# A change to a kernel

A Trainium2 kernel in raw Bass. Each change is traced through the code before it is run; then its result is given, and at the end why.

## The inputs

From the reference program:

~~~python
D_MODEL = 1024
BATCH = 1
SEQ = 256
DEPTH = 1
N_MEM = 256
HEAD_DIM = 64
FOX_HEADS = D_MODEL // HEAD_DIM
FOX_W = FOX_HEADS * HEAD_DIM
SB_HEADS = D_MODEL // HEAD_DIM
SB_W = SB_HEADS * HEAD_DIM
LRU_W = D_MODEL
LRU_BLOCKS = D_MODEL // HEAD_DIM
LRU_BW = LRU_W // LRU_BLOCKS
LRU_CONV = 4
LRU_C = 8.0
MEM_HEADS = 4
MEM_HD = D_MODEL // MEM_HEADS
MEM_W = MEM_HEADS * MEM_HD
N_BRANCH = 4
BRANCH_W = D_MODEL
D_FF = ((8 * D_MODEL // 3 + 255) // 256) * 256
FFN_CONV = 3
Q_BLOCK = 128
EPS = 1e-6
N_IN = 3 * FOX_W + FOX_HEADS + 2 * LRU_W + 3 * SB_W + MEM_W + N_BRANCH * D_MODEL
DEPTH_2 = 2
GRID_W = 64
CTX_LEN = 256
N_HEADS = 8
N_KV_HEADS = 2
HEAD_DIM_2 = 128
Q_PER_KV = N_HEADS // N_KV_HEADS
ROPE_THETA = 10000.0
GLA_HEADS = 4
GLA_DK = D_MODEL // 2 // GLA_HEADS
GLA_DV = D_MODEL // GLA_HEADS
GLA_RANK = 16
GLA_TAU = 16.0
GLA_CHUNK = 64
CONV_CH = D_MODEL
CONV_WIDTH = 31
D_FF_2 = -(-8 * D_MODEL // (3 * 256)) * 256
ALPHA = (2.0 * DEPTH_2) ** 0.25
def setup_inputs(seed=0):
    out = dict(first_inputs(seed))
    for name, value in second_inputs(seed + 1).items():
        if name != "x":
            out[name + "_2"] = value
    return out
def setup_inputs(seed=0):
    import zlib
    import numpy as np
    out = dict(_drawn_inputs(seed))
    spreads = {}
    factors = {'attn_norm_g': 6.676,
     'mem_norm_g': 8.0,
     'fox_q_norm_g': 8.0,
     'fox_k_norm_g': 8.0,
     'lru_conv_b': 5.65,
     'lru_b_a': 8.0,
     'lru_b_x': 8.0,
     'mem_q_norm_g': 8.0,
     'mem_k_norm_g': 8.0,
     'b_gate': 8.0,
     'ffn_norm_g': 4.93,
     'ffn_conv_b': 8.0,
     'ctx_2': 8.0,
     'c_ctx_2': 8.0,
     'b_ada_2': 6.706,
     'q_norm_2': 8.0,
     'k_norm_2': 8.0,
     'w_att_o_2': 7.4,
     'gla_w_a2_2': 8.0,
     'gla_b_a_2': 8.0,
     'gla_norm_2': 8.0,
     'conv_b_dw_2': 8.0,
     'conv_ln_g_2': 8.0,
     'conv_ln_b_2': 8.0}
    for name, (base, spread) in spreads.items():
        noise = np.random.default_rng([zlib.crc32(name.encode()), seed]).standard_normal(out[name].shape)
        drawn = base * np.exp(spread * noise) if base else spread * noise
        out[name] = jnp.asarray(drawn.astype(out[name].dtype))
    for name, factor in factors.items():
        out[name] = (out[name] * factor).astype(out[name].dtype)
    return out
~~~

## The kernel

This version passes the check below. Parts that the changes do not touch are left out, as marked.

~~~python
from contextlib import ExitStack
import numpy as np
import concourse.bass as bass
from concourse import mybir
F32 = mybir.dt.float32
BF16 = mybir.dt.bfloat16
U32 = mybir.dt.uint32
ALU = mybir.AluOpType
ACT = mybir.ActivationFunctionType
AX = mybir.AxisListType.X
P = 128
D = 1024
KC = D // P
S = 256
T2 = 2 * S
CTX = slice(0, S)
XS = slice(S, T2)
D_FF = 2816
FT = D_FF // P
LAYERS = 2
EPS = 1e-6
ALPHA = (2.0 * LAYERS) ** 0.25
NEG = -2.0 ** 100
SLOTS = 8
# ... lines 25 to 30 left out
ACT_SET_SIGMOID = 2
# ... lines 32 to 39 stand in the diff
    return 0 if kind == "ln_mixer" else first_column(layer)
# ... lines 41 to 60 left out
    at, out = 0, {}
# ... lines 62 to 82 left out
class Tally:
    def __init__(self, nc, ctx, counted):
        self.nc, self.ctx, self.counted = nc, ctx, counted
        self.primed = set(counted.get("primed", {}))
        self.sems, self.seen = {}, {}
    def sem(self, name):
        if name not in self.sems:
# ... lines 90 to 97 stand in the diff
        self.attends = not kind.endswith("_first")
        self.projects = not kind.endswith("_last")
        self.now = plan[number - 1][2] if kind.endswith("_last") else turn
        self.next = 0 if kind.endswith("_first") else turn + 1
    def start(self, name):
        counts = self.tally.counted.get(name, {})
        base = int(name in self.tally.primed) + sum(self.plan[p][2] * n for p, n in counts.items() if p < self.number)
        return self.turn * counts.get(self.number, 0) + base
    def unit(self, name):
        return 16 if name.startswith("loaded") else 1
    def done(self, name, k=0):
        return self.tally.sem(name), (self.start(name) + (k + 1)) * self.unit(name)
    def before(self, name, k=0):
        if self.number == min(self.tally.counted.get(name, {self.number: 0})):
            self.tally.seen.setdefault("primed", {})[name] = 1
        return self.tally.sem(name), (self.start(name) + k) * self.unit(name)
    def earlier(self, name, k):
        counts = self.tally.counted.get(name, {})
        n = int(name in self.tally.primed) + sum(self.plan[p][2] * n for p, n in counts.items() if p < self.number)
        return self.tally.sem(name), max(1, n - k)
    def so_far(self, name):
# ... lines 119 to 126 stand in the diff
    with ExitStack() as ctx:
        tally = Tally(nc, ctx, counted)
        def sb(name, *shape):
            return ctx.enter_context(nc.sbuf_tensor(name, [P, *shape], F32))
        X = sb("X", KC, T2)
        H = sb("H", KC, T2)
        YG = sb("YG", 3 * KC * T2)
        MX = sb("MX", KC, T2)
        SQ = sb("SQ", KC, T2)
        WORK = sb("WORK", 6144)
        PR = sb("PR", N_PARAMS)
        CN = sb("CN", N_CONSTS)
# ... lines 139 to 146 stand in the diff
        Y1 = [YG[:, n * KC * S:(n + 1) * KC * S].rearrange("p (c t) -> p c t", c=KC) for n in range(4)]
        Y2 = [YG[:, n * KC * T2:(n + 1) * KC * T2].rearrange("p (c t) -> p c t", c=KC) for n in range(3)]
        G = YG[:, 0:FT * T2].rearrange("p (c t) -> p c t", c=FT)
        SQF = SQ[:, :, :].rearrange("p c t -> p (c t)")
        MXF = MX[:, :, :].rearrange("p c t -> p (c t)")
# ... lines 152 to 155 left out
        def work(at, *shape):
            n = int(np.prod(shape))
            v = WORK[:, at:at + n]
            if len(shape) == 2:
                v = v.rearrange("p (a b) -> p a b", a=shape[0])
            return v
# ... lines 162 to 180 left out
        block = ctx.enter_context(nc.Block())
        def run(engine, bodies, prologue=None, ahead=(), heads=None):
            for number, (kind, layer, turns, _) in enumerate(plan):
                if number and (kind, layer) not in ahead:
                    engine.wait_ge(tally.sem("phase_done"), WORKERS * number)
                if kind == "lru_in":
                    engine.wait_ge(tally.sem("late_inputs"), 48)
                if kind == "stick":
                    engine.wait_ge(tally.sem("strict_cast"), 1)
                if prologue is not None:
# ... lines 191 to 199 stand in the diff
                            body(Step(tally, plan, number, turn))
                engine.drain().then_inc(tally.sem("phase_done"), 1)
        def soft_max(dve, s, k, logits, segments):
            dve.wait_ge(*s.done("logits", k))
# ... lines 204 to 291 left out
        dist = work(3072, 2, T2)
        eq, ek = work(4096, T2), work(4608, T2)
# ... lines 294 to 308 left out
        conv_sg = work(1024, T2)
# ... lines 310 to 318 stand in the diff
        att_ks = [SQF[:, 1024:1536], work(2048, T2)]
# ... lines 320 to 328 left out
        up_s = work(0, 2, T2)
        up_c = work(1024, 2, T2)
# ... lines 331 to 335 left out
        EVEN, ODD = slice(0, KC, 2), slice(1, KC, 2)
        t_sum = [MXF[:, i * KC * P:(i + 1) * KC * P].rearrange("p (c t) -> p c t", c=KC // 2) for i in range(4)]
# ... lines 338 to 343 stand in the diff
            sp.dma_start(PR[:, lam], params[:, lam]).then_inc(tally.sem("lam_loaded"), 16)
            for h in range(2):
                sp.dma_start(X[:, 4 * h:4 * h + 4, XS], x_in[:, 4 * h:4 * h + 4, :]).then_inc(tally.sem(f"x_loaded{h}"), 16)
# ... lines 347 to 357 left out
                        sp.wait_ge(tally.sem("unit"), last_use[slot])
# ... lines 359 to 371 left out
                            sp.wait_ge(tally.sem("unit"), turn * n + (first - n + u + 1))
# ... lines 373 to 381 left out
        def _(pe):
# ... lines 383 to 419 left out
                m.then_inc(tally.sem("mem_variance"), 1)
# ... lines 421 to 429 stand in the diff
                    pe.wait_ge(*s.before(f"taken_out{k}"))
# ... lines 431 to 568 left out
            def up(s):
                cols = slice(S if s.plan[s.number][0] == "up1" else first_column(s.layer), T2)
                for j in range(2):
                    pe.wait_ge(*s.before(f"hidden{j}"))
                    for u in range(2):
                        if j == 0 and u == 0:
                            pe.wait_ge(*s.done("loaded0"))
                            for c in range(KC):
# ... lines 577 to 589 stand in the diff
                acc = [bank[3 * j][:, 0:n] for j in range(2)]
                top = [bank[3 * j + 1][:, 0:n] for j in range(2)]
                cross = [bank[3 * j + 2][:, 0:n] for j in range(2)]
                def product(out, w, b, first=False):
                    for c in range(KC // 2):
                        m = pe.matmul(out, w[:, c, :], b[:, c, :], start=first and c == 0, stop=c == KC // 2 - 1,
                                      skip_group_check=not first)
# ... lines 597 to 603 stand in the diff
                            normalised(s, c, c0)
# ... lines 605 to 608 left out
                pe.wait_ge(tally.sem("t_summed"), 4 * s.layer + 4)
# ... lines 610 to 631 left out
            def down(s):
                c0 = S if s.plan[s.number][0] == "down1" else first_column(s.layer)
                cols = slice(0, S) if s.plan[s.number][0] == "down1" else slice(c0, T2)
                for j in range(2):
                    pe.wait_ge(*s.before(f"added{j}"))
                    for q in range(3):
# ... lines 638 to 643 stand in the diff
                pe.wait_ge(*s.earlier("affine", (KC - 1 - c) * (2 if c0 == 0 else 1)))
            def layernorm(s):
                c0 = norm_column(s.plan[s.number][0], s.layer)
                kind = s.plan[s.number][0]
# ... lines 648 to 740 left out
            def gla(s):
# ... lines 742 to 746 left out
                for d in range(2):
                    m = pe.matmul(bank[4 + d][:, :], W[0][0:48, d, :], glr[0:48, :], start=True, stop=True)
# ... lines 749 to 755 stand in the diff
                        pe.wait_ge(*s.before("v_taken"))
# ... lines 757 to 816 left out
                for e in range(2):
                    pe.wait_ge(*s.done("r_taken", e))
                    es = slice(e * P, (e + 1) * P)
                    for c in active:
# ... lines 821 to 825 left out
                        if c != orderb[0]:
# ... lines 827 to 833 stand in the diff
                cols = slice(first_column(s.layer), T2)
# ... lines 835 to 843 left out
            run(pe, {"prepare": prepare, "fox": fox, "lru_in": lru_in,
                     "stick": stick,
                     "memory": memory, "merge1": merge1, "out1": out_tiles, "norm_ffn1": norm_ffn1, "up1": up,
# ... lines 847 to 853 stand in the diff
        def _(act):
# ... lines 855 to 860 left out
            def rsqrt(s, out_ap, mean_ap, tmp, factor=1.0, name="rstd", eps=EPS):
                act.activation(tmp, mean_ap, ACT.Ln, bias=eps).then_inc(*s.tick("act"))
                fence(s)
                act.activation(out_ap, tmp, ACT.Exp, scale=-0.5, bias=float(np.log(factor)))\
                   .then_inc(*s.tick(name))
# ... lines 866 to 877 left out
            def square_mem(c):
                act.wait_ge(tally.sem("mem_loaded"), 16)
                act.activation(SQ[:, c, CTX], MX[:, c, CTX], ACT.Square).then_inc(tally.sem("mem_squared"), 1)
            def mem_rstd():
                act.wait_ge(tally.sem("mem_variance"), 1)
                act.activation(tile_sum[:, CTX], bank[3][:, 0:S], ACT.Ln, bias=EPS).then_inc(tally.sem("mem_rstd"), 1)
# ... lines 884 to 890 stand in the diff
                act.activation(e, y, ACT.Abs).then_inc(*s.tick("act"))
# ... lines 892 to 898 stand in the diff
                    act.wait_ge(*s.before("variance"))
                act.activation(sq2[:, j, 0:width], bank[j][:, 0:width], ACT.Square).then_inc(*s.tick("qk_squared"))
# ... lines 901 to 1006 left out
            def norm_ffn1(s):
                for c in range(KC):
                    act.activation(SQ[:, c, XS], X[:, c, XS], ACT.Square).then_inc(*s.tick("squared"))
                act.wait_ge(*s.done("variance"))
                rsqrt(s, work(0, S), bank[0][:, 0:S], work(512, S))
            def up1(s):
# ... lines 1013 to 1019 stand in the diff
                    act.wait_ge(*s.before(f"{freed}{j}"))
                    act.activation(held[j][:, i, 0:n], bank[3 * j][:, 0:n], ACT.Copy).then_inc(*s.tick(f"{made}_held{j}"))
                def gate(j, half, made):
                    act.wait_ge(*s.done(f"{made}{j}"))
# ... lines 1024 to 1030 left out
                for j in range(2):
# ... lines 1032 to 1037 stand in the diff
            def layernorm(s, dest, scale, shift):
# ... lines 1039 to 1101 left out
            def gla(s):
# ... lines 1103 to 1156 left out
                for u in range(2):
                    act.wait_ge(*s.done("unit", 5 + u))
# ... lines 1159 to 1167 stand in the diff
                act.wait_ge(*s.before("glu"))
                act.activation(conv_sg[:, 0:n], bank[1][:, 0:n], ACT.Sigmoid).then_inc(*s.tick("glu_sig"))
                for b in range(2):
                    act.wait_ge(*s.done("unit", 2 + 2 * b))
                    act.wait_ge(*s.before(f"mixed{b}"))
                    act.activation(sg2[:, b, 0:n], bank[2 + 2 * b][:, 0:n], ACT.Sigmoid).then_inc(*s.tick(f"gate{b}"))
            bodies = {"prepare": prepare, "fox": fox, "lru_in": lru_in,
# ... lines 1175 to 1181 stand in the diff
                    "conv": ACT_SET_SIGMOID, "conv_norm": ACT_SET_LN_EXP, "post_mixer": ACT_SET_LN_EXP,
# ... lines 1183 to 1185 left out
        def _(dve):
            def link(s, instruction):
                instruction.then_inc(*s.tick("dve"))
                dve.wait_ge(*s.so_far("dve"))
            def prepare(s):
# ... lines 1191 to 1214 left out
# ... lines 1215 to 1221 stand in the diff
                for c in range(KC):
# ... lines 1223 to 1225 left out
                dve.wait_ge(tally.sem("mem_normed"), 1)
# ... lines 1227 to 1233 stand in the diff
                for k, rows in enumerate((slice(64, FW), slice(0, FW - 64))):
# ... lines 1235 to 1349 left out
                    o.then_inc(*s.tick("q_taken"))
# ... lines 1351 to 1369 stand in the diff
                    dve.wait_ge(*s.done("unit", 2 * n + 1))
                    dve.wait_ge(*s.done(f"gate{n}"))
# ... lines 1372 to 1375 left out
                    else:
                        link(s, dve.tensor_tensor(sg[:, n, 0:w], sg[:, n, 0:w], bank[2 * n + 1][:, 0:w], ALU.mult))
# ... lines 1378 to 1385 stand in the diff
                c0 = first_column(s.layer)
# ... lines 1387 to 1393 left out
            def out1(s):
                for u in range(4):
# ... lines 1396 to 1416 stand in the diff
                    o = dve.tensor_scalar(up_s[:, 0, part * S:(part + 1) * S], b[:, part * S - c0:(part + 1) * S - c0],
# ... lines 1418 to 1430 left out
            def down2(s):
# ... lines 1432 to 1442 stand in the diff
                    g = bank[2 * j]
# ... lines 1444 to 1451 left out
                    dve.wait_ge(*s.done(f"gate_sig{j}"))
                    link(s, dve.tensor_tensor(c[:, 0:S], c[:, 0:S], up_s[:, j, 0:S], ALU.mult))
# ... lines 1454 to 1462 stand in the diff
                t = [v[:, :, 0:n] for v in t_sum]
                b11, b12, b21, b22 = (H[:, rows, cols] for rows in (EVEN, ODD) for cols in (left, right))
                made = tally.sem("t_summed")
                dve.tensor_tensor(t[0], b11, b12, ALU.subtract).then_inc(made, 1)
                dve.wait_ge(made, 4 * layer + 1)
                dve.scalar_tensor_tensor(t[1], t[0], -1.0, b22, ALU.mult, ALU.subtract).then_inc(made, 1)
                dve.tensor_tensor(t[2], b22, b12, ALU.subtract).then_inc(made, 1)
# ... lines 1470 to 1475 stand in the diff
                def sum_weights(j):
                    a, b = W[j], W[2 + j]
                    made = f"w_summed{j}"
                    dve.wait_ge(*s.done(f"loaded{j}"))
# ... lines 1480 to 1491 left out
                def corner(j):
                    dve.wait_ge(*s.done("unit", j))
                    dve.wait_ge(*s.done(f"v3_held{j}"))
                    add(held[j][:, 3, 0:n], held[j][:, 2, 0:n], bank[3 * j + 2][:, 0:n]).then_inc(*s.tick(f"corner_taken{j}"))
                def gated(j, half):
                    c = up_c[:, j, half * n:(half + 1) * n]
# ... lines 1498 to 1508 stand in the diff
                def right_hidden(j):
                    c = gated(j, 1)
                    dve.wait_ge(*s.done(f"corner_taken{j}"))
                    dve.scalar_tensor_tensor(G[:, s.turn * 2 + j, c0 + n:T2], c, -1.0, held[j][:, 3, 0:n], ALU.mult, ALU.mult)\
                       .then_inc(*s.tick(f"hidden{j}"))
                for j in range(2):
                    sum_weights(j)
# ... lines 1516 to 1531 stand in the diff
                link(s, o)
            def layernorm(s):
# ... lines 1534 to 1591 left out
            def gla(s):
# ... lines 1593 to 1675 left out
                silu(0)
# ... lines 1677 to 1683 stand in the diff
                link(s, o)
# ... lines 1685 to 1723 left out
            run(dve, {"prepare": prepare, "fox": fox, "lru_in": lru_in,
                      "stick": stick, "memory": memory, "merge1": merge1, "out1": out1, "norm_ffn1": norm_ffn1,
# ... lines 1726 to 1732 stand in the diff
            for name in sorted(tally.primed):
                pool.nop().then_inc(tally.sem(name), 1)
            number = {kind: n for n, (kind, layer, _, _) in reversed(list(enumerate(plan)))}
# ... lines 1736 to 1746 stand in the diff
def unit(w, col, width=P):
    rows = w.shape[0]
    out = np.zeros((P, KC, P), np.float32)
    out[:, 0:rows // P, :] = w[:, col:col + P].reshape(rows // P, P, P).transpose(1, 0, 2)
    return out.reshape(P, KC * P)
def weight_stream(a):
# ... lines 1753 to 1778 left out
    for l in range(LAYERS):
# ... lines 1780 to 1782 left out
        glu, gate = r + 1024, r + 1024 + 2048
# ... lines 1784 to 1796 left out
        out += [unit(w, gate + 2 * D + i * P) for i in range(8)]
# ... lines 1798 to 1804 stand in the diff
# ... lines 1805 to 1812 left out
    for at in (0, 32, 64, 96):
# ... lines 1814 to 1838 left out
    def put(name, block, at=0):
        block = np.asarray(block, np.float32)
# ... lines 1841 to 1863 left out
    half = P // 2
# ... lines 1865 to 1868 left out
    cols = np.arange(T2)
# ... lines 1870 to 1872 left out
    rows = np.arange(P)[:, None] % 64
# ... lines 1874 to 1880 left out
def kernel(**inputs):
# ... lines 1882 to 1889 left out
    def build(counted):
        nc = bacc.Bacc("TRN2", target_bir_lowering=False, num_devices=1)
        ins = {k: nc.dram_tensor(k, v.shape, F32, kind="ExternalInput").ap() for k, v in arrays.items()}
        out = nc.dram_tensor("out", (P, KC, S), F32, kind="ExternalOutput").ap()
        return nc, program(nc, out=out, counted=counted, **ins)
    _, counted = build({})
    _, counted = build(counted)
    nc, _ = build(counted)
# ... lines 1898 to 1900 left out
~~~

## The check

Each version is built for the chip and then run in the instruction-level simulator with its race detector on. The run must end, and the outputs must be finite and agree with the reference within bounds. A version can fail by a data race, a semaphore race, a deadlock, NaN or inf, wrong values, a read of memory that it has not written, or a refusal by the build. The simulator fills memory that was never written with NaN and refuses most reads of bytes that still belong to an earlier tile.

## Change 1, to the kernel above

~~~diff
--- before.py
+++ after.py
@@ -32,8 +32,17 @@
 ACT_SET_LN_EXP = 6
 WORKERS = 3
 ADA_TILES = 48
-ADA_SLOTS = 2
-ADA_MERGE, ADA_UP, ADA_DOWN = 6, 2, 6
+ADA_SLOTS = 6
+ADA_TURNS = {"merge1": (8, 0, 6), "out1": (2, 0, 3), "up1": (11, 0, 2), "before_down1": (1, 2, 4), "down1": (4, 0, 4)}
+def ada_plan():
+    first, loads, kept, out, slots = 0, [0] * ADA_SLOTS, 0, {}, []
+    for name, (turns, slot, count) in ADA_TURNS.items():
+        out[name] = (first, list(loads), kept, slot, count)
+        slots += list(range(slot, slot + count)) * turns
+        loads = [n + (turns if slot <= u < slot + count else 0) for u, n in enumerate(loads)]
+        first, kept = first + turns * count, kept + turns
+    return out, slots, kept
+ADA_AT, ADA_SLOT_OF, ADA_KEPT = ada_plan()
 def first_column(layer):
     return 0 if layer < LAYERS - 1 else S
 def norm_column(kind, layer):
@@ -90,8 +99,9 @@
             self.sems[name] = self.ctx.enter_context(self.nc.semaphore(name))
         return self.sems[name]
 class Step:
-    def __init__(self, tally, plan, number, turn):
+    def __init__(self, tally, plan, number, turn, counting=True):
         self.tally, self.plan, self.number, self.turn = tally, plan, number, turn
+        self.counting = counting
         self.made = {}
         self.layer = plan[number][1]
         kind = plan[number][0]
@@ -119,8 +129,9 @@
         return self.tally.sem(name), self.start(name) + self.made.get(name, 0)
     def tick(self, name):
         self.made[name] = self.made.get(name, 0) + 1
-        row = self.tally.seen.setdefault(name, {})
-        row[self.number] = row.get(self.number, 0) + 1
+        if self.counting:
+            row = self.tally.seen.setdefault(name, {})
+            row[self.number] = row.get(self.number, 0) + 1
         return self.tally.sem(name), self.unit(name)
 def program(nc, params, consts, stream, ada, cond, x_in, mem_in, ctx_in, out, counted):
     plan = phases()
@@ -139,8 +150,9 @@
         slots = sb("W", SLOTS, KC, P)
         W = [slots[:, u] for u in range(SLOTS)]
         small = sb("small", 64)
-        MODS = [sb(f"MOD{l}", ADA_TILES, 2) for l in range(LAYERS)]
-        ada_sums = sb("ada_sums", ADA_MERGE, 2)
+        MOD = sb("MOD", LAYERS * ADA_TILES, 2)
+        MODS = [MOD[:, l * ADA_TILES:(l + 1) * ADA_TILES, :] for l in range(LAYERS)]
+        ada_sums = sb("ada_sums", ADA_SLOTS, 2)
         tile_sum = sb("tile_sum", T2)
         lru_c = sb("lru_c", KC)
         bank = [ctx.enter_context(nc.psum_tensor(f"bank{b}", [P, 512], F32)) for b in range(8)]
@@ -191,9 +203,15 @@
                     prologue(kind)
                 if heads is not None and kind in heads:
                     heads[kind](layer)
-                body = bodies.get(kind.removesuffix("_first").removesuffix("_last"))
+                body = bodies.get((kind, layer), bodies.get(kind.removesuffix("_first").removesuffix("_last")))
                 if body is not None:
-                    if turns == 1:
+                    if isinstance(body, tuple):
+                        begin, middle, end = body
+                        begin(Step(tally, plan, number, 0, counting=False))
+                        with engine.Fori(0, turns - 1) as turn:
+                            middle(Step(tally, plan, number, turn), Step(tally, plan, number, turn + 1))
+                        end(Step(tally, plan, number, turns - 1, counting=False))
+                    elif turns == 1:
                         body(Step(tally, plan, number, 0))
                     else:
                         with engine.Fori(0, turns) as turn:
@@ -310,9 +328,10 @@
         sg2 = work(1536, 2, T2)
         sg_conv = work(1024, KC, T2)
         cond_rows = [MX[:, 4 * j:4 * j + 4, CTX] for j in range(2)]
-        cond_sig = work(2048, KC, S)
+        cond_sig = SQ[:, :, XS]
         ada_junk = work(2048, 4, S)
-        ada_w = [work(4096 + u * 1024, 4, S) for u in range(ADA_SLOTS)]
+        ada_w = [work(4096, 4, S), work(5120, 4, S), SQ[:, 0:4, CTX], SQ[:, 4:8, CTX], work(3072, 4, S),
+                 YG[:, FT * T2:FT * T2 + D].rearrange("p (c t) -> p c t", c=4)]
         mem_v = SQF[:, 0:512].rearrange("p (t e) -> p t e", t=2)
         att_n = SQF[:, 0:512]
         att_t = SQF[:, 512:768]
@@ -338,6 +357,17 @@
         w_sum = [[SQF[:, (4 * j + i) * 512:(4 * j + i + 1) * 512].rearrange("p (c m) -> p c m", c=KC // 2)
                   for i in range(4)] for j in range(2)]
         held = [work(2048 + j * 1024, 4, S) for j in range(2)]
+        HF, WF, half = H[:, :, :].rearrange("p c t -> p (c t)"), slots[:, :, :, :].rearrange("p u c m -> p (u c m)"), FT // 2 * S
+        g_sum = [v.rearrange("p (c t) -> p c t", c=FT // 2)
+                 for v in (HF[:, 0:half], MXF[:, 0:half], SQF[:, 0:half], WORK[:, 1024:1024 + half])]
+        tails = [HF[:, half:], MXF[:, half:], SQF[:, half:], WF[:, 6 * D:8 * D]]
+        places = [[(3, 0), (3, 512), (0, 512)], [(3, 1024), (3, 1536), (0, 896)],
+                  [(0, 0), (1, 0), (1, 512)], [(2, 0), (2, 512), (1, 896)]]
+        d_sum = [[tails[r][:, at:at + (3 if q == 2 else 4) * P].rearrange("p (c m) -> p c m", m=P)
+                  for q, (r, at) in enumerate(row)] for row in places]
+        down_held = work(1024 + half, 3, S)
+        down_u = work(1024 + half + 3 * S, 3, S)
+        down_gate = sb("down_gate", KC, 2)
         @block.sync
         def _(sp):
             lam = slice(PCOL["lru_lam"], PCOL["lru_lam"] + KC)
@@ -421,9 +451,9 @@
             def forget(s):
                 wf = PR[:, PCOL["wf"]:PCOL["wf"] + KC * FW].rearrange("p (c m) -> p c m", c=KC)
                 for c in range(KC):
-                    pe.wait_ge(*s.done("attn_normed", c))
+                    pe.wait_ge(*s.done("chunk_normed", c))
                     m = pe.matmul(bank[7][0:FW, 0:S], wf[:, c, :], H[:, c, XS], start=c == 0, stop=c == KC - 1)
-                m.then_inc(*s.tick("forget_logits"))
+                m.then_inc(*s.tick("logits"))
             def pv_pair(s, values, weights):
                 o = [bank[7][64 * k:64 * k + 64, 0:S] for k in range(2)]
                 for k in range(2):
@@ -577,13 +607,16 @@
                                 if s.plan[s.number][0] == "up2":
                                     normalised(s, c, cols.start)
                                 else:
-                                    pe.wait_ge(*s.earlier("ffn_normed", KC - 1 - c))
+                                    pe.wait_ge(*s.earlier("chunk_normed", KC - 1 - c))
                                 m = pe.matmul(bank[0][:, 0:T2 - cols.start], W[0][:, c, :], H[:, c, cols],
                                               start=c == 0, stop=c == KC - 1)
                             m.then_inc(*s.tick("unit"))
                         else:
                             project(s, 2 * j + u, bank[2 * j + u][:, 0:T2 - cols.start], cols)
             def up2(s):
+                if s.layer:
+                    up(s)
+                    return
                 c0 = first_column(s.layer)
                 left, right = split(c0)
                 n = (T2 - c0) // 2
@@ -597,7 +630,7 @@
                     return m
                 for j in range(2):
                     pe.wait_ge(*s.before(f"first_taken{j}"))
-                    pe.wait_ge(*s.before(f"left_hidden{j}"))
+                    pe.wait_ge(*s.before(f"acc_taken{j}"))
                     pe.wait_ge(*s.done(f"loaded{j}"))
                     for c in range(KC):
                         if j == 0:
@@ -638,6 +671,48 @@
                         u = 3 * j + q
                         project(s, u, bank[j][:, 0:T2 - c0], cols, src=G[:, 8 * q:min(8 * q + 8, FT), :],
                                 k=min(8, FT - 8 * q), first=q == 0, last=q == 2)
+            def down_strassen(s):
+                acc, top, cross = (bank[b][:, 0:S] for b in range(3))
+                def product(out, w, b, parts=(0, 1, 2), first=False, resumed=True):
+                    ends = {}
+                    for q in parts:
+                        n = 3 if q == 2 else 4
+                        for c in range(n):
+                            ends[q] = pe.matmul(out, w[q][:, c, :], b[:, 4 * q + c, :], start=first and q == 0 and c == 0,
+                                          stop=q == 2 and c == n - 1, skip_group_check=resumed and not first)
+                    return ends
+                def chunks(u, rows):
+                    return [W[u + q][:, rows, :] for q in range(3)]
+                def hidden(rows, cols):
+                    return G[:, slice(rows.start, FT, 2), cols]
+                pe.wait_ge(*s.before("acc_taken0"))
+                for u in range(3):
+                    pe.wait_ge(*s.done(f"loaded{u}"))
+                product(acc, chunks(0, EVEN), hidden(EVEN, CTX), first=True)[2].then_inc(*s.tick("p10"))
+                pe.wait_ge(*s.before("first_taken0"))
+                product(top, chunks(0, ODD), hidden(ODD, CTX), first=True)[2].then_inc(*s.tick("p20"))
+                pe.wait_ge(tally.sem("t_summed"), 6)
+                pe.wait_ge(*s.done("p1_held0"))
+                pe.wait_ge(*s.done("w_summed0", 1))
+                product(acc, d_sum[1], g_sum[1])[2].then_inc(*s.tick("v20"))
+                pe.wait_ge(*s.before("cross_taken0"))
+                pe.wait_ge(*s.done("w_summed0", 3))
+                ends = product(cross, d_sum[0], g_sum[0], (0, 1), first=True)
+                for q in range(2):
+                    ends[q].then_inc(*s.tick("unit"))
+                pe.wait_ge(tally.sem("t_summed"), 7)
+                pe.wait_ge(*s.done("v2_held0"))
+                product(acc, d_sum[2], g_sum[2])[2].then_inc(*s.tick("v30"))
+                product(cross, d_sum[0], g_sum[0], (2,), resumed=False)[2].then_inc(*s.tick("unit"))
+                pe.wait_ge(tally.sem("t_summed"), 8)
+                pe.wait_ge(*s.done("v3_held0"))
+                for u in range(3):
+                    pe.wait_ge(*s.done(f"loaded{3 + u}"))
+                ends = product(acc, chunks(3, ODD), g_sum[3])
+                for q in range(3):
+                    ends[q].then_inc(*s.tick("unit"))
+                pe.wait_ge(*s.done("corner_taken0"))
+                product(cross, d_sum[3], hidden(ODD, XS))[2].then_inc(*s.tick("c120"))
             def norm_ffn1(s):
                 mean_square(s, bank[0][:, 0:S], XS, "variance")
             def normalised(s, c, c0):
@@ -749,7 +824,7 @@
                 m.then_inc(*s.tick("unit"))
                 pe.wait_ge(*s.before("scored"))
                 project(s, 1, bank[1][:, :], slice(0, T2))
-                pe.wait_ge(*s.before("gla_rstd"))
+                pe.wait_ge(*s.before("head_rstd"))
                 project(s, 2, bank[0][:, 0:n], slice(c0, T2))
                 def value_half(t, half):
                     if t == 0 and half == 0:
@@ -827,7 +902,7 @@
                             m = pe.matmul(o, states[:, 1, c, es], qdecay[:, 1, cs], start=False, stop=True)
                 m.then_inc(*s.tick("gla_out"))
                 for e in range(2):
-                    pe.wait_ge(*s.done("gla_squared", e))
+                    pe.wait_ge(*s.done("head_squared", e))
                     m = pe.matmul(bank[0][:, 0:n], const("mean256"), dist[:, e, 0:n], start=e == 0, stop=e == 1)
                 m.then_inc(*s.tick("variance"))
             def conv(s):
@@ -847,7 +922,7 @@
                      "down1": down, "ln_mixer": layernorm, "attend": attend,
                      "gla": gla, "conv": conv, "conv_norm": layernorm, "merge2": merge2,
                      "out2": out_tiles,
-                     "post_mixer": layernorm, "ln_ffn": layernorm, "up2": up2, "down2": down, "post_ffn": layernorm},
+                     "post_mixer": layernorm, "ln_ffn": layernorm, "up2": up2, "down2": down, "post_ffn": layernorm, ("down2", 0): down_strassen},
                 ahead=[("fox_first", 0), ("up1", 0), ("attend_first", 0), ("attend_first", 1), ("up2", 0), ("up2", 1)]
                 + follows)
         @block.scalar
@@ -884,7 +959,7 @@
                 act.wait_ge(tally.sem("mem_rstd"), 1)
                 act.activation(tile_sum[:, CTX], tile_sum[:, CTX], ACT.Exp, scale=-0.5).then_inc(tally.sem("mem_rstd"), 1)
             def forget(s):
-                act.wait_ge(*s.done("forget_logits"))
+                act.wait_ge(*s.done("logits"))
                 y, e = small_f[0:FW, 0, :], small_f[0:FW, 1, :]
                 act.activation(y, bank[7][0:FW, 0:S], ACT.Identity, bias=par("bf", 0, FW)).then_inc(*s.tick("act"))
                 fence(s)
@@ -892,7 +967,7 @@
                 fence(s)
                 act.activation(e, e, ACT.Exp, scale=-1.0).then_inc(*s.tick("act"))
                 fence(s)
-                act.activation(e, e, ACT.Ln, bias=1.0).then_inc(*s.tick("forget_ln"))
+                act.activation(e, e, ACT.Ln, bias=1.0).then_inc(*s.tick("log1p"))
             def square_pair(s, j, unit_event, width):
                 act.wait_ge(*s.done("unit", unit_event))
                 if j == 0:
@@ -1013,7 +1088,16 @@
                 for j in range(2):
                     act.wait_ge(*s.done(f"gate_conv{j}"))
                     act.activation(up_s[:, j, 0:S], up_c[:, j, 0:S], ACT.Sigmoid).then_inc(*s.tick(f"gate_sig{j}"))
+            def up2_plain(s):
+                n = T2 - first_column(s.layer)
+                for j in range(2):
+                    act.wait_ge(*s.done("unit", 2 * j))
+                    act.wait_ge(*s.before(f"hidden{j}"))
+                    act.activation(up_s[:, j, 0:n], bank[2 * j][:, 0:n], ACT.Sigmoid).then_inc(*s.tick(f"gate_sig{j}"))
             def up2(s):
+                if s.layer:
+                    up2_plain(s)
+                    return
                 n = (T2 - first_column(s.layer)) // 2
                 def hold(j, i, made, freed):
                     act.wait_ge(*s.done(f"{made}{j}"))
@@ -1032,6 +1116,13 @@
                     hold(j, 2, "v3", "corner_taken")
                 for j in range(2):
                     gate(j, 1, "cross_taken")
+            def down_strassen(s):
+                x = X[:, bass.ds(s.turn * 2, 2), :]
+                act.activation(x, x, ACT.Copy, scale=ALPHA).then_inc(*s.tick("x_scaled"))
+                for i, (made, freed, b) in enumerate((("p10", "first_taken0", 0), ("v20", "cross_taken0", 0), ("v30", "corner_taken0", 0))):
+                    act.wait_ge(*s.done(made))
+                    act.wait_ge(*s.before(freed))
+                    act.activation(down_held[:, i, :], bank[b][:, 0:S], ACT.Copy).then_inc(*s.tick(f"{made[:-1]}_held0"))
             def condition(layer):
                 act.wait_ge(tally.sem("cond_loaded"), 16)
                 act.activation(cond_sig, MX[:, :, CTX], ACT.Sigmoid).then_inc(tally.sem("cond_sig"), 1)
@@ -1159,9 +1250,9 @@
                     act.activation(gr[:, u, 0:n], bank[6 + u][:, 0:n], ACT.Exp, scale=-1.0).then_inc(*s.tick("r_exp"))
                 act.wait_ge(*s.done("gla_out"))
                 for e in range(2):
-                    act.activation(dist[:, e, 0:n], bank[6 + e][:, 0:n], ACT.Square).then_inc(*s.tick("gla_squared"))
+                    act.activation(dist[:, e, 0:n], bank[6 + e][:, 0:n], ACT.Square).then_inc(*s.tick("head_squared"))
                 act.wait_ge(*s.done("variance"))
-                rsqrt(s, eq[:, 0:n], bank[0][:, 0:n], ek[:, 0:n], 1.0, "gla_rstd")
+                rsqrt(s, eq[:, 0:n], bank[0][:, 0:n], ek[:, 0:n], 1.0, "head_rstd")
             def conv(s):
                 n = T2 - first_column(s.layer)
                 act.wait_ge(*s.done("unit", 1))
@@ -1175,7 +1266,7 @@
                       "stick": stick, "memory": memory, "merge1": merge1, "norm_ffn1": norm_ffn1, "up1": up1,
                       "ln_mixer": ln_mixer, "attend": attend, "gla": gla,
                       "conv": conv, "conv_norm": conv_norm, "post_mixer": post_mixer, "ln_ffn": ln_ffn,
-                      "up2": up2, "post_ffn": post_ffn}
+                      "up2": up2, "post_ffn": post_ffn, ("down2", 0): down_strassen}
             sets = {"prepare": ACT_SET_LN_EXP, "lru_in": ACT_SET_SIGMOID, "stick_first": ACT_SET_LN_EXP,
                     "merge1": ACT_SET_SIGMOID,
                     "norm_ffn1": ACT_SET_LN_EXP, "up1": ACT_SET_SIGMOID, "ln_mixer": ACT_SET_LN_EXP,
@@ -1215,7 +1306,7 @@
                 dve.wait_ge(*s.done("rstd"))
                 for c in range(KC):
                     dve.scalar_tensor_tensor(H[:, c, XS], X[:, c, XS], par("attn_g", c), work(1024, S), ALU.mult, ALU.mult)\
-                       .then_inc(*s.tick("attn_normed"))
+                       .then_inc(*s.tick("chunk_normed"))
                 forget(s)
             def norm_mem(layer):
                 dve.wait_ge(tally.sem("mem_rstd"), 2)
@@ -1227,7 +1318,7 @@
                 dve.memset(tile_sum[:, :], 0.0)
             def forget(s):
                 y, e = small_f[0:FW, 0, :], small_f[0:FW, 1, :]
-                dve.wait_ge(*s.done("forget_ln"))
+                dve.wait_ge(*s.done("log1p"))
                 link(s, dve.scalar_tensor_tensor(e, y, 0.0, e, ALU.min, ALU.subtract))
                 link(s, dve.memset(y, 1.0))
                 link(s, dve.tensor_tensor_scan(forget_f[0:FW, :], y, e, 0.0, ALU.mult, ALU.add))
@@ -1351,19 +1442,21 @@
             def condition(layer):
                 dve.wait_ge(tally.sem("cond_sig"), 1)
                 dve.tensor_tensor(MX[:, :, CTX], MX[:, :, CTX], cond_sig, ALU.mult).then_inc(tally.sem("ada_done"), 1)
-            def ada_tile(n, k):
-                u = k % ADA_SLOTS
-                dve.wait_ge(tally.sem("ada_done"), n + (k + 1))
-                dve.wait_ge(tally.sem(f"ada_loaded{u}"), (n + (k - u)) * 8 + 16)
+            def ada_tile(name, turn, k):
+                first, loads, _, slot, count = ADA_AT[name]
+                u = slot + k
+                dve.wait_ge(tally.sem("ada_done"), turn * count + (first + k + 1))
+                dve.wait_ge(tally.sem(f"ada_loaded{u}"), turn * 16 + (loads[u] + 1) * 16)
                 dve.scalar_tensor_tensor(ada_junk, ada_w[u], 1.0, cond_rows[0], ALU.mult, ALU.mult,
                                          accum_out=ada_sums[:, k, 0:1])
                 dve.scalar_tensor_tensor(ada_w[u], ada_w[u], 1.0, cond_rows[1], ALU.mult, ALU.mult,
                                          accum_out=ada_sums[:, k, 1:2]).then_inc(tally.sem("ada_done"), 1)
-            def ada_keep(n, layer, tile, count, kept):
-                dve.wait_ge(tally.sem("ada_done"), n + (count + 1))
-                dve.tensor_copy(MODS[layer][:, bass.ds(tile, count), :], ada_sums[:, 0:count, :])\
+            def ada_keep(name, turn):
+                first, _, kept, _, count = ADA_AT[name]
+                dve.wait_ge(tally.sem("ada_done"), turn * count + (first + count + 1))
+                dve.tensor_copy(MOD[:, bass.ds(turn * count + first, count), :], ada_sums[:, 0:count, :])\
                    .then_inc(tally.sem("ada_kept"), 1)
-                dve.wait_ge(tally.sem("ada_kept"), kept)
+                dve.wait_ge(tally.sem("ada_kept"), turn + (kept + 1))
             def merge(s, count, cols):
                 w = T2 - cols.start
                 for n in range(count):
@@ -1378,8 +1471,8 @@
                         dve.tensor_tensor(dest, dest, sg[:, n, 0:w], ALU.add).then_inc(*s.tick(f"mixed{n}"))
                     dve.wait_ge(*s.done(f"mixed{n}"))
                     for k in ((0, 1), (2,), (3, 4), (5,))[n]:
-                        ada_tile(s.turn * ADA_MERGE, k)
-                ada_keep(s.turn * ADA_MERGE, 0, s.turn * ADA_MERGE, ADA_MERGE, s.turn + 1)
+                        ada_tile("merge1", s.turn, k)
+                ada_keep("merge1", s.turn)
             def merge1(s):
                 merge(s, 4, XS)
             def merge2(s):
@@ -1396,21 +1489,21 @@
                     dve.wait_ge(*s.done("unit", u))
                     t = X[:, s.turn * 4 + u, XS]
                     dve.tensor_tensor(t, t, bank[u][:, 0:S], ALU.add).then_inc(*s.tick(f"added{u}"))
+                    if u < 3:
+                        ada_tile("out1", s.turn, u)
+                ada_keep("out1", s.turn)
             def ada_before_down1(layer):
-                n = ADA_TILES + ADA_UP * 11
-                for k in range(2):
-                    ada_tile(n, k)
-                ada_keep(n, 1, n - ADA_TILES, 2, 8 + 11 + 1)
+                for k in range(4):
+                    ada_tile("before_down1", 0, k)
+                ada_keep("before_down1", 0)
             def down1(s):
-                n = s.turn * ADA_DOWN + (ADA_TILES + ADA_UP * 11 + 2)
                 for j in range(2):
                     dve.wait_ge(*s.done("unit", 3 * j + 2))
                     t = X[:, s.turn * 2 + j, XS]
                     dve.tensor_tensor(t, t, bank[j][:, 0:S], ALU.add).then_inc(*s.tick(f"added{j}"))
-                    for k in range(3 * j, 3 * j + 3):
-                        ada_tile(n, k)
-                ada_keep(n, 1, s.turn * ADA_DOWN + (ADA_UP * 11 + 2), ADA_DOWN,
-                         s.turn + (8 + 11 + 1 + 1))
+                    for k in range(2 * j, 2 * j + 2):
+                        ada_tile("down1", s.turn, k)
+                ada_keep("down1", s.turn)
             def gated_add(s, u, tile, b, gate):
                 c0 = first_column(s.layer)
                 for part in ([0, 1] if c0 == 0 else [1]):
@@ -1432,11 +1525,83 @@
                 for j in range(2):
                     dve.wait_ge(*s.done("unit", 3 * j + 2))
                     gated_add(s, j, s.turn * 2 + j, bank[j], 40)
+            def sum_down(s, i):
+                n = s.turn
+                a, b = [W[q] for q in range(3)], [W[3 + q] for q in range(3)]
+                if i == 0:
+                    for u in range(6):
+                        dve.wait_ge(*s.done(f"loaded{u}"))
+                    dve.wait_ge(*s.before("c120"))
+                for q in range(3):
+                    even, odd = slice(0, 6 if q == 2 else 8, 2), slice(1, 6 if q == 2 else 8, 2)
+                    one, two = ((b[q][:, even, :], b[q][:, odd, :]), (d_sum[0][q], a[q][:, even, :]),
+                                (a[q][:, even, :], b[q][:, even, :]), (d_sum[1][q], a[q][:, odd, :]))[i]
+                    o = dve.tensor_tensor(d_sum[i][q], one, two, ALU.add)
+                o.then_inc(*s.tick("w_summed0"))
+                if i != 2:
+                    dve.wait_ge(*s.done("w_summed0", i))
+            def sum_g(i):
+                b11, b12, b21, b22 = (G[:, slice(first, FT, 2), cols] for first in range(2) for cols in (CTX, XS))
+                made = tally.sem("t_summed")
+                if i == 0:
+                    dve.tensor_tensor(g_sum[0], b11, b12, ALU.subtract).then_inc(made, 1)
+                elif i == 1:
+                    dve.wait_ge(made, 5)
+                    dve.scalar_tensor_tensor(g_sum[1], g_sum[0], -1.0, b22, ALU.mult, ALU.subtract).then_inc(made, 1)
+                elif i == 2:
+                    dve.tensor_tensor(g_sum[2], b22, b12, ALU.subtract).then_inc(made, 1)
+                else:
+                    dve.wait_ge(made, 6)
+                    dve.scalar_tensor_tensor(g_sum[3], g_sum[1], -1.0, b21, ALU.mult, ALU.subtract).then_inc(made, 1)
+            def down_begin(s):
+                link(s, dve.tensor_scalar(down_gate[:, :, :], MODS[0][:, 40:48, :], -1.0, None, ALU.mult))
+                for i in (0, 1):
+                    sum_g(i)
+                for i in (0, 1):
+                    sum_down(s, i)
+                sum_g(2)
+                for i in (2, 3):
+                    sum_down(s, i)
+                sum_g(3)
+            def down_parts(s):
+                tile = s.turn * 2
+                def add(u, part, block, sign):
+                    gate = (MODS[0][:, bass.ds(tile + u + 40, 1), 1 - part:2 - part] if sign > 0 else
+                            down_gate[:, bass.ds(tile + u, 1), 1 - part:2 - part]).rearrange("p a b -> p (a b)")
+                    x = X[:, tile + u, part * S:(part + 1) * S]
+                    return dve.scalar_tensor_tensor(x, block, gate, x, ALU.mult, ALU.add)
+                def join(i, held, b, made):
+                    dve.tensor_tensor(down_u[:, i, :], down_held[:, held, :], bank[b][:, 0:S], ALU.add)\
+                       .then_inc(*s.tick(made))
+                    dve.wait_ge(*s.done(made))
+                def total(u):
+                    link(s, dve.tensor_tensor(tile_sum[:, :], tile_sum[:, :], X[:, tile + u, :], ALU.add))
+                dve.wait_ge(*s.done("p1_held0"))
+                dve.wait_ge(*s.done("p20"))
+                join(0, 0, 1, "first_taken0")
+                dve.wait_ge(*s.done("x_scaled"))
+                link(s, add(0, 0, down_u[:, 0, :], 1))
+                dve.wait_ge(*s.done("v3_held0"))
+                dve.wait_ge(*s.done("unit", 2))
+                join(1, 2, 2, "corner_taken0")
+                link(s, add(1, 1, down_u[:, 1, :], -1))
+                dve.wait_ge(*s.done("unit", 5))
+                add(1, 0, bank[0][:, 0:S], -1).then_inc(*s.tick("acc_taken0"))
+                dve.wait_ge(*s.done("acc_taken0"))
+                total(1)
+                dve.wait_ge(*s.done("c120"))
+                join(2, 1, 2, "cross_taken0")
+                link(s, add(0, 1, down_u[:, 2, :], 1))
+                total(0)
+            def down_middle(s, following):
+                down_parts(s)
+                for i in range(4):
+                    sum_down(following, i)
             def norm_ffn1(s):
                 dve.wait_ge(*s.done("rstd"))
                 for c in range(KC):
                     dve.scalar_tensor_tensor(H[:, c, XS], X[:, c, XS], par("ffn_g", c), work(0, S), ALU.mult, ALU.mult)\
-                       .then_inc(*s.tick("ffn_normed"))
+                       .then_inc(*s.tick("chunk_normed"))
             def up1(s):
                 for j in range(2):
                     f = s.turn * 2 + j
@@ -1454,9 +1619,21 @@
                     dve.wait_ge(*s.done("unit", 2 * j + 1))
                     dve.tensor_tensor(G[:, f, 0:S], c[:, 0:S], bank[2 * j + 1][:, 0:S], ALU.mult)\
                        .then_inc(*s.tick(f"hidden{j}"))
-                    ada_tile(s.turn * ADA_UP + ADA_TILES, j)
-                ada_keep(s.turn * ADA_UP + ADA_TILES, 1, s.turn * ADA_UP, ADA_UP, s.turn + (8 + 1))
+                    ada_tile("up1", s.turn, j)
+                ada_keep("up1", s.turn)
+            def up2_plain(s):
+                c0 = first_column(s.layer)
+                n = T2 - c0
+                for j in range(2):
+                    f = s.turn * 2 + j
+                    dve.wait_ge(*s.done(f"gate_sig{j}"))
+                    link(s, dve.tensor_tensor(up_c[:, j, 0:n], up_s[:, j, 0:n], bank[2 * j][:, 0:n], ALU.mult))
+                    dve.wait_ge(*s.done("unit", 2 * j + 1))
+                    dve.tensor_tensor(G[:, f, c0:T2], up_c[:, j, 0:n], bank[2 * j + 1][:, 0:n], ALU.mult)\
+                       .then_inc(*s.tick(f"hidden{j}"))
             def sum_hidden(layer):
+                if layer:
+                    return
                 c0 = first_column(layer)
                 left, right = split(c0)
                 n = (T2 - c0) // 2
@@ -1470,6 +1647,9 @@
                 dve.wait_ge(made, 4 * layer + 2)
                 dve.scalar_tensor_tensor(t[3], t[1], -1.0, b21, ALU.mult, ALU.subtract).then_inc(made, 1)
             def up2(s):
+                if s.layer:
+                    up2_plain(s)
+                    return
                 c0 = first_column(s.layer)
                 n = (T2 - c0) // 2
                 add = lambda o, a, b: dve.tensor_tensor(o, a, b, ALU.add)
@@ -1498,11 +1678,11 @@
                     dve.wait_ge(*s.done(f"gate_sig{j}", half))
                     link(s, dve.tensor_tensor(c, c, up_s[:, j, half * n:(half + 1) * n], ALU.mult))
                     return c
-                def left_hidden(j):
+                def acc_taken(j):
                     c = gated(j, 0)
                     dve.wait_ge(*s.done("unit", 2 + j))
                     dve.scalar_tensor_tensor(G[:, s.turn * 2 + j, c0:c0 + n], c, -1.0, bank[3 * j][:, 0:n], ALU.mult, ALU.mult)\
-                       .then_inc(*s.tick(f"left_hidden{j}"))
+                       .then_inc(*s.tick(f"acc_taken{j}"))
                 def cross(j):
                     dve.wait_ge(*s.done(f"c12{j}"))
                     add(up_c[:, j, n:2 * n], held[j][:, 1, 0:n], bank[3 * j + 2][:, 0:n]).then_inc(*s.tick(f"cross_taken{j}"))
@@ -1516,16 +1696,16 @@
                     first(j)
                 for j in range(2):
                     corner(j)
-                left_hidden(0)
+                acc_taken(0)
                 cross(0)
-                left_hidden(1)
+                acc_taken(1)
                 cross(1)
                 for j in range(2):
                     right_hidden(j)
             def modulation(s):
                 mod = MODS[s.layer]
                 b = PR[:, PCOL[f"b_ada{s.layer}"]:PCOL[f"b_ada{s.layer}"] + 48].rearrange("p (c o) -> p c o", o=1)
-                dve.wait_ge(tally.sem("ada_kept"), 8 + 11 + 1 + 4)
+                dve.wait_ge(tally.sem("ada_kept"), ADA_KEPT)
                 link(s, dve.tensor_tensor(mod[:, :, :], mod[:, :, :], wide(b, 2), ALU.add))
                 for at in (8, 32):
                     o = dve.tensor_scalar(mod[:, at:at + 8, :], mod[:, at:at + 8, :], 1.0, None, ALU.add)
@@ -1677,7 +1857,7 @@
                 state(1)
                 state(2)
                 silu(1)
-                dve.wait_ge(*s.done("gla_rstd"))
+                dve.wait_ge(*s.done("head_rstd"))
                 for e in range(2):
                     o = dve.scalar_tensor_tensor(dist[:, e, 0:n], bank[6 + e][:, 0:n], par(f"gla_g{s.layer}", e),
                                                  eq[:, 0:n], ALU.mult, ALU.mult)
@@ -1726,7 +1906,7 @@
                       "up1": up1, "down1": down1, "ln_mixer": layernorm,
                       "attend": attend, "gla": gla, "conv": conv, "conv_norm": layernorm, "merge2": merge2,
                       "out2": out2, "post_mixer": layernorm, "ln_ffn": layernorm, "up2": up2, "down2": down2,
-                      "post_ffn": layernorm},
+                      "post_ffn": layernorm, ("down2", 0): (down_begin, down_middle, down_parts)},
                 heads={"lru_in": norm_mem, "stick_first": cast_strict, "merge1": condition, "down1": ada_before_down1, "up2": sum_hidden})
         @block.gpsimd
         def _(pool):
@@ -1736,11 +1916,13 @@
             pool.wait_ge(tally.sem("phase_done"), WORKERS * number["memory_first"])
             pool.dma_start(MX[:, :, CTX], cond).then_inc(tally.sem("cond_loaded"), 16)
             pool.wait_ge(tally.sem("phase_done"), WORKERS * number["merge1"])
-            for n in range(LAYERS * ADA_TILES):
-                if n >= ADA_SLOTS:
-                    pool.wait_ge(tally.sem("ada_done"), n - ADA_SLOTS + 2)
-                pool.dma_start(ada_w[n % ADA_SLOTS], ada[n].rearrange("p (c t) -> p c t", c=4))\
-                    .then_inc(tally.sem(f"ada_loaded{n % ADA_SLOTS}"), 16)
+            last = {}
+            for n, u in enumerate(ADA_SLOT_OF):
+                if u in last:
+                    pool.wait_ge(tally.sem("ada_done"), last[u] + 2)
+                pool.dma_start(ada_w[u], ada[n].rearrange("p (c t) -> p c t", c=4))\
+                    .then_inc(tally.sem(f"ada_loaded{u}"), 16)
+                last[u] = n
     return tally.seen
 def columns(v):
     return np.asarray(v).reshape(-1, P).T
@@ -1798,7 +1980,8 @@
         out += [unit(a["w_conv_o_2"][l], i * P) for i in range(8)]
         out += [unit(a["w_out_2"][l], i * P) for i in range(8)]
         for f in range(0, FT, 2):
-            out += [unit(a[name][l], (f + j) * P) for name in ("w_ff_gate_2", "w_ff_up_2") for j in range(2)]
+            tiles = [("w_ff_gate_2", f), ("w_ff_up_2", f), ("w_ff_gate_2", f + 1), ("w_ff_up_2", f + 1)]
+            out += [unit(a[name][l], i * P) for name, i in (tiles if l else tiles[0::2] + tiles[1::2])]
         for i in range(8):
             out += [unit(a["w_ff_down_2"][l][q_ * D:(q_ + 1) * D], i * P) for q_ in range(3)]
     return np.stack(out)
~~~

### Trace

1. Hunks in order.
 - ADA plan: 6 slots and per-phase (turns, slot, count).
 - `Step` gains `counting`, and `tick` skips the tally when it is false.
 - `MODS` become slices of one `MOD`, and `ada_sums` has 6 rows.
 - `run` accepts a tuple body: begin, a Fori over `turns - 1`, end.
 - `cond_sig` moves to SQ XS; `ada_w` covers WORK, SQ CTX and the YG tail.
 - New views: g_sum, d_sum, down_held, down_u, down_gate.
 - Semaphore renames: chunk_normed, logits, log1p, head_squared, head_rstd, acc_taken.
 - Layer 1 `up2` becomes plain.
 - `down_strassen` on PE and ACT, with `down_begin/middle/parts` on DVE, for ("down2", 0).
 - The ada loads and the `ada_tile` calls are re-planned; out1 now does ada work.
 - The weight stream order for layer 1 up tiles changes.

2. ADA counts. Tiles: 8·6=48, 2·3=6, 11·2=22, 1·4=4, 4·4=16, total 96. Kept: 8+2+11+1+4=26 = `ADA_KEPT`. Loads before each phase: out1 slots 0-2 have 8; up1 slots 0,1 have 10; before_down1 slot 2 has 10 and slots 3-5 have 8; down1 has 21, 21, 11, 9. The DVE wait `turn * 16 + (loads[u] + 1) * 16` gives 144 for the first out1 tile, which is that slot's ninth load. Pool for n=80 has last[0]=74 and waits `ada_done` ≥ 76; tile 74 brings it from 75 to 76. For n=82, last[2]=76 gives 78, reached by tile 76. No cycle.

3. Does any ada slot collide? Slot 5 is YG 11264..12288: `G` ends at FT*T2 = 11264, and Y1 ends at 8192. Slot 4 is WORK 3072..4096; `up_c` ends at 2048 and `ada_junk` at 3072. Slots 2 and 3 are SQ CTX, while `norm_ffn1` squares into XS. Loads start only after `pool.wait_ge(tally.sem("phase_done"), WORKERS * number["merge1"])`. ACT's `run` call and the definition of `sg` are left out, so no finding rests there.

4. Renamed semaphores. `start` sums earlier phases' counts, so a merged name is offset automatically. up1 uses `earlier("chunk_normed", KC - 1 - c)`: with prepare 8 and norm_ffn1 8, chunk 0 waits 9 and chunk 7 waits 16, which are the right chunks. `acc_taken0` is primed once in up2, giving 1, then 11 turns make 12; down2's first `before` waits 12. Apart from Pool's priming `nop`, the printed incrementers of each name stay on one engine.

5. Space and shapes. half = 11·256 = 2816, tails are 1280 words, the furthest place in a tail is 896+384 = 1280. WORK: g_sum[3] 1024..3840, down_held ..4608, down_u ..5376, inside 6144. SBUF growth is 4 more ada_sums rows (32 bytes) plus down_gate (64 bytes).

6. PE and ACT in down_strassen. Unit ticks are 2+1+3 = 6 per turn. DVE reads bank2 after unit 2, and PE resumes it for c120 after `corner_taken0`. bank0 is resumed after the p1, v2 and v3 holds and reused after `acc_taken0`. bank1 is reused after `first_taken0`. t_summed goes 4→5,6,7,8, matching the waits 6, 7, 8. These close.

7. The uncounted begin and end: do real increments equal the tallied ones? For `w_summed0`, begin gives 4, three middles give 4 each, end gives none: 16. Tally: 4 per turn from `following` × 4 turns = 16. Equal. For `first_taken0`, begin 0, middle 3, end 1: 4, tally 4. Equal.

8. Same question for "dve". `link` ticks it. In `down_parts` the links are add(0,0), add(1,1), total(1), add(0,1), total(0): 5. `sum_down` has none, so the middle tallies 5 per turn, 20 over 4 turns. But `down_begin` opens with `link(s, dve.tensor_scalar(down_gate[:, :, :], ...))` under `counting=False`: one real increment that no row counts. Real total: 1+15+5 = 21.

9. Let b be the value before the phase. The begin raises dve to b+1 and its own wait, b+1, is right. In turn 0 a fresh Step has `start` = b and `made` empty:
 - add(0,0): raises to b+2, waits b+1, already true.
 - add(1,1): to b+3, waits b+2.
 - total(1): to b+4, waits b+3.
 - add(0,1): to b+5, waits b+4.
 - total(0): to b+6, waits b+5.
 Each wait is met by the previous link. Turn 1 starts from b+5 tallied against b+6 real, so the lag persists.

10. Does another wait cover each dependency? add(1,1) is followed by add(1,0), whose `acc_taken0` is waited before total(1); as a later instruction on the strict-FIFO Vector queue, its completion plausibly covers the earlier one. total(1) is followed by the `cross_taken0` wait in `join`, likewise. But after `link(s, add(0, 1, down_u[:, 2, :], 1))` comes `total(0)` directly. add(0,1) writes `X[:, tile, 256:512]`; total(0) reads `X[:, tile + 0, :]`, all 512 columns. The only wait between them is dve ≥ b+4, which total(1) meets. The read-after-write is unordered, in every turn.

11. Does one engine's order excuse this? The Trainium skill's Vector engine page states that the drain after each op does not make a same-engine read-after-write safe: the tail of a tile just written was measured stale without a semaphore. The passing code's `link` exists to supply that wait.

12. Could something rebalance the lag? `start` uses only tallied rows, and rebuilding with `counted` reproduces 5 for this phase. Afterwards the tally assumes b+20 while the semaphore holds b+21, so later DVE links, such as `up2_plain`'s link on `up_c` followed by its read, wait one too few. All increments come from one queue in a fixed order, so no unordered increments compete for a wait; nothing stalls, because the count is too high rather than too low.

13. Layer 1 up: the stream order gate f, up f, gate f+1, up f+1 matches units 2j and 2j+1 in `project`, and `hidden{j}` guards the banks. This holds.

14. Weighing: the ada plan, the banks and the weight sums close on counted waits. The uncounted `dve` increment is certain on every schedule and first bites at total(0) in turn 0 of layer 0 down2, as a write and read of X with no ordering. Forecast: the race detector reports a data race there.

Verdict before the run: it fails with a data race (chance of passing: 6 in 100).

### Result

The version failed with a data race.

~~~text
RaceCondition: Single-core race (core 0)
READ(X) without proper synchronization with prior op WRITE(X) which is DVE instruction #2002, but this READ is only synchronized with DVE instructions through #2001.
Prior Instruction I-9495 : DVE TensorScalarPtr out=[dt.float32@X_set:R[DVE_tmp_9493][[4096, 128], [1, 256]]] in=[dt.float32@WORK_set+5120:[[6144, 128], [1, 256]], dt.float32@MOD_set:R[DVE_tmp_9498][[192, 128], [1, 1]], dt.float32@X_set:R[DVE_tmp_9493][[4096, 128], [1, 256]]] op0=AluOpType.mult reverse0=False op1=AluOpType.add reverse1=False apply_transpose=False is_tensor_scalar_addr=False is_scalar_tensor_tensor=True is_tensor_tensor_scan=False negate_second_output=False  update:S[dve]++1
Current Instruction I-9503 : DVE TensorTensor wait:S[dve]>=R[DVE_tmp_9500] out=[dt.float32@tile_sum_set:[[512, 128], [1, 512]]] in=[dt.float32@tile_sum_set:[[512, 128], [1, 512]], dt.float32@X_set:R[DVE_tmp_9421][[4096, 128], [1, 512]]] op=AluOpType.add  update:S[dve]++1
~~~

## Trying a fix

Steps 8 to 10 found it: write #2002 is add(0,1), the read is `total(0)`, and the read is synchronized only through #2001. The repair can remove the uncounted increment; `sum_g(1)`'s wait for `t_summed` 5 already orders `down_gate`. No other begin or end tick is unbalanced.

~~~diff
--- before.py
+++ after.py
@@ -1555,5 +1555,5 @@
                     dve.scalar_tensor_tensor(g_sum[3], g_sum[1], -1.0, b21, ALU.mult, ALU.subtract).then_inc(made, 1)
             def down_begin(s):
-                link(s, dve.tensor_scalar(down_gate[:, :, :], MODS[0][:, 40:48, :], -1.0, None, ALU.mult))
+                dve.tensor_scalar(down_gate[:, :, :], MODS[0][:, 40:48, :], -1.0, None, ALU.mult)
                 for i in (0, 1):
                     sum_g(i)
~~~

Without that tick the phase makes 20 increments of `dve`, as tallied, so each link waits for its own write, in layer 1 too. `down_gate` is written before `sum_g(0)`, whose completion `sum_g(1)` waits for. That relies on a later Vector instruction's wait covering an earlier one, as `sum_down` does over its three chunks. No semaphore or space is added. The remaining risk is a second fault in the new phase or in left-out code. Chance of passing: 82 in 100.

The patched version passed the check.

The run confirms the count: with the uncounted tick gone, the race is gone and nothing else failed in the simulator; the patched version was not run on a chip. It is a cure that keeps the whole change. It gives up only the own completion wait of `down_gate`, which now rests on a later Vector wait. Moving the tick from `dve` to `t_summed`, with the later fixed waits on `t_summed` raised by one, would also take the uncounted increment off `dve`, and would keep a completion count for `down_gate`.

## Why change 1 failed

The deciding rule is in the code: a real tick that no tallied tick matches makes every later `so_far` value one short. Before the change each real tick in a body was also tallied, so each link waited for its own increment.

The Trainium skill's Vector engine page says that consecutive Vector ops with no semaphore between them are not safe for a read after a write. Its measured stale read of a tile began at the written tail; here 256 other columns come first, so harm on a chip is possible but unsettled.

The trace in hindsight. Steps 8 to 10 decided it, and their counts (5 links per turn, 21 against 20, a wait for b+4) hold.

Step 5 is false twice. "4 more ada_sums rows (32 bytes)": the buffer had `ADA_MERGE` = 6 rows and now has `ADA_SLOTS` = 6, so it does not grow; only `down_gate` adds 64 bytes. "tails are 1280 words, the furthest place in a tail is 896+384 = 1280" holds for three tails; the fourth, `WF[:, 6 * D:8 * D]`, has 2048 words, and its furthest place ends at 1536+512 = 2048. Both still fit.

Step 10's cover by later waits is marked "plausibly"; the patched version rests on the same kind of cover for `down_gate`, and the check accepts it. Step 3 names two left-out pieces of code and rests no finding on them. Step 12's later drift was not reached in the failing run; the patched version lacks it.

To carry over. When a loop is split into a begin, a counted middle and an end that skips the tally, compare real and tallied increments for every semaphore ticked in each part, helper calls such as `link` included. One surplus increment lets later waits on a running count pass one instruction early.
